# A change to a kernel

A Trainium2 kernel in Tile. Each change is traced through the code before it is run; then its result is given, and at the end why.

## The inputs

From the reference program:

~~~python
D_MODEL = 2048
BATCH = 1
SEQ = 256
DEPTH = 2
GRID_W = 64
HEAD_DIM = 128
N_HEADS = 16
N_KV = 4
GROUP = N_HEADS // N_KV
Q_WIDTH = N_HEADS * HEAD_DIM
KV_WIDTH = N_KV * HEAD_DIM
AXIS_DIM = HEAD_DIM // 2
ROPE_THETA = 10000.0
Q_BLOCK = 128
N_FOURIER_GROUPS = 4
FOURIER_GROUP_DIM = 256
F_WIDTH = N_FOURIER_GROUPS * FOURIER_GROUP_DIM
IN_WIDTH = Q_WIDTH + 2 * KV_WIDTH + F_WIDTH
N_BRANCHES = 2
MEM_TOKENS = 256
X_HEADS = 4
X_HEAD_DIM = 128
X_WIDTH = X_HEADS * X_HEAD_DIM
D_FF = 5632
CONV_WIDTH = 3
EPS = 1e-6
kernel_name = "hybrid_gqa_fourier_memxattn_convffn_encoder"
_drawn_inputs = setup_inputs
def setup_inputs(seed: int = 0) -> dict:
    key = jax.random.key(seed)
    ks = jax.random.split(key, 24)
    L = DEPTH
    def dense(k, shape, fan_in):
        return jax.random.normal(k, shape, jnp.float32) * (fan_in ** -0.5)
    def gain(k, shape):
        return 1.0 + 0.02 * jax.random.normal(k, shape, jnp.float32)
    return {
        'x': jax.random.normal(ks[0], (BATCH, SEQ, D_MODEL), jnp.float32),
        'mem': jax.random.normal(ks[1], (BATCH, MEM_TOKENS, D_MODEL), jnp.float32),
        'mix_pre_g': gain(ks[2], (L, D_MODEL)),
        'w_in': dense(ks[3], (L, D_MODEL, IN_WIDTH), D_MODEL),
        'q_norm_g': gain(ks[4], (L, HEAD_DIM)),
        'k_norm_g': gain(ks[5], (L, HEAD_DIM)),
        'w_attn_o': dense(ks[6], (L, Q_WIDTH, D_MODEL), Q_WIDTH),
        'w_four_o': dense(ks[7], (L, F_WIDTH, D_MODEL), F_WIDTH),
        'w_gate': dense(ks[8], (L, D_MODEL, N_BRANCHES * D_MODEL), D_MODEL),
        'b_gate': 0.01 * jax.random.normal(ks[9], (L, N_BRANCHES * D_MODEL), jnp.float32),
        'w_mix_o': dense(ks[10], (L, D_MODEL, D_MODEL), D_MODEL),
        'mix_post_g': gain(ks[11], (L, D_MODEL)),
        'xa_pre_g': gain(ks[12], (L, D_MODEL)),
        'mem_norm_g': gain(ks[13], (L, D_MODEL)),
        'w_xq': dense(ks[14], (L, D_MODEL, X_WIDTH), D_MODEL),
        'w_xkv': dense(ks[15], (L, D_MODEL, 2 * X_WIDTH), D_MODEL),
        'w_xo': dense(ks[16], (L, X_WIDTH, D_MODEL), X_WIDTH),
        'xa_post_g': gain(ks[17], (L, D_MODEL)),
        'ffn_pre_g': gain(ks[18], (L, D_MODEL)),
        'w_up': dense(ks[19], (L, D_MODEL, 2 * D_FF), D_MODEL),
        'conv_w': dense(ks[20], (L, CONV_WIDTH, 2 * D_FF), CONV_WIDTH),
        'conv_b': 0.01 * jax.random.normal(ks[21], (L, 2 * D_FF), jnp.float32),
        'w_down': dense(ks[22], (L, D_FF, D_MODEL), D_FF),
        'ffn_post_g': gain(ks[23], (L, D_MODEL)),
    }
def setup_inputs(seed=0):
    import zlib
    import numpy as np
    out = dict(_drawn_inputs(seed))
    spreads = {}
    factors = {'q_norm_g': 8.0,
     'k_norm_g': 8.0,
     'b_gate': 8.0,
     'mix_post_g': 2.939,
     'xa_pre_g': 3.614,
     'xa_post_g': 3.38,
     'ffn_pre_g': 2.933,
     'conv_b': 6.088,
     'ffn_post_g': 4.243}
    for name, (base, spread) in spreads.items():
        noise = np.random.default_rng([zlib.crc32(name.encode()), seed]).standard_normal(out[name].shape)
        drawn = base * np.exp(spread * noise) if base else spread * noise
        out[name] = __import__('jax').numpy.asarray(drawn.astype(out[name].dtype))
    for name, factor in factors.items():
        out[name] = (out[name] * factor).astype(out[name].dtype)
    return out
~~~

## The kernel

This version passes the check below.

~~~python
from contextlib import ExitStack
import numpy as np
import concourse.bass as bass
import concourse.tile as tile
from concourse import mybir
from concourse._compat import with_exitstack
F32 = mybir.dt.float32
F32R = mybir.dt.float32r
AF = mybir.ActivationFunctionType
ALU = mybir.AluOpType
AX = mybir.AxisListType
PSUM = bass.MemoryType.PSUM
P = 128
D = 2048
T = 256
L = 2
KT = D // P
NH = 16
NKV = 4
GRP = NH // NKV
DFF = 5632
NQ = 4
QK = DFF // P // NQ
EPS = 1e-6
UW = 2048
HW = 1024
O_MIXPRE, O_MIXPOST, O_XAPRE, O_MEMG, O_XAPOST, O_FFNPRE, O_FFNPOST = range(0, 112, 16)
O_BG, O_CW0, O_CW1, O_CW2, O_CB, O_QG, O_KG, NPAR = 112, 144, 232, 320, 408, 496, 497, 498
C_ID, C_COS, C_SIN, NCON = 0, 128, 384, 640
C_T1, C_CC, C_SC, NDFT = 0, 512, 1024, 1536
@with_exitstack
def encoder(ctx: ExitStack, tc: tile.TileContext, t, out):
    nc = tc.nc
    def pool(name, bufs=1, **kw):
        return ctx.enter_context(tc.tile_pool(name=name, bufs=bufs, **kw))
    cp = pool("const")
    big = pool("big")
    wp = pool("weights", 2)
    t1 = pool("tmp1", 5)
    t2 = pool("tmp2", 5)
    sm = pool("small", 4)
    ps_mm = pool("ps_mm", 4, space=PSUM)
    ps_sc = pool("ps_sc", 2, space=PSUM)
    ps_pt = pool("ps_pt", 1, space=PSUM)
    ps_pv = pool("ps_pv", 1, space=PSUM)
    ones = cp.tile([P, P], F32, tag="ones", name="ones")
    nc.vector.memset(ones, 1.0)
    eps_t = cp.tile([P, 1], F32, tag="eps", name="eps_t")
    nc.vector.memset(eps_t, EPS)
    zero_t = cp.tile([P, 2], F32, tag="zero", name="zero_t")
    nc.vector.memset(zero_t, 0.0)
    con = cp.tile([P, NCON], F32, tag="con", name="con")
    ident = con[:, C_ID : C_ID + P]
    cos_t = con[:, C_COS : C_COS + T]
    sin_t = con[:, C_SIN : C_SIN + T]
    pars = [cp.tile([P, NPAR], F32, tag=f"par{l}", name=f"par{l}") for l in range(L)]
    X = big.tile([P, KT, T], F32, tag="X", name="X")
    def load_x(k, n):
        nc.sync.dma_start(X[:, k : k + n], t["x"][:, k * T : (k + n) * T].rearrange("p (k n) -> p k n", k=n))
    def tmp1(name, dt=F32):
        return t1.tile([P, T], dt, tag="t1", name=name)
    def tmp2(name, dt=F32):
        return t2.tile([P, 2, T], dt, tag="t2", name=name)
    def psum(name):
        return ps_mm.tile([P, 512], F32, tag="mm", name=name)
    def psum_pv(name):
        return ps_pv.tile([P, 512], F32, tag="pv", name=name)
    def psum_pt(name):
        return ps_pt.tile([P, 512], F32, tag="pt", name=name)
    def load(src, n=UW, loads=1):
        w = wp.tile([P, UW], F32, tag="w32", name="w32")
        m = n // loads
        for c in range(0, n, m):
            nc.sync.dma_start(w[:, c : c + m], src[:, c : c + m])
        return w
    class Unit:
        def __init__(self, src, n=UW, w=None):
            self.n = n
            self.w = load(src, n) if w is None else w
            self.parts = []
        def split(self, pieces=None):
            for c in range(HW * len(self.parts), self.n, HW):
                if pieces == 0:
                    break
                pieces = pieces and pieces - 1
                m = min(HW, self.n - c)
                hi = wp.tile([P, HW], F32R, tag="whi", name="whi", bufs=4)
                nc.scalar.copy(hi[:, :m], self.w[:, c : c + m])
                lo = wp.tile([P, HW], F32R, tag="wlo", name="wlo", bufs=4)
                nc.vector.tensor_sub(lo[:, :m], self.w[:, c : c + m], hi[:, :m].bitcast(F32))
                self.parts.append((hi, lo))
        def __call__(self, col, width=P):
            hi, lo = self.parts[col // HW]
            c = col % HW
            return hi[:, c : c + width], lo[:, c : c + width]
    def unit(src, n=UW):
        w = Unit(src, n)
        w.split()
        return w
    def block(ps, w, col, a, first, last):
        hi, lo = w(col)
        nc.tensor.matmul(ps, hi, a, start=first, stop=False, skip_group_check=True)
        nc.tensor.matmul(ps[:, :T], lo, a[:, 0:T], start=False, stop=last, skip_group_check=True)
    def block_merged(ps, w, col, a, first, last):
        hi, lo = w(col)
        for i, (x, y) in enumerate(((hi, a[:, :T]), (hi, a[:, T:]), (lo, a[:, :T]))):
            nc.tensor.matmul(ps[:, :T], x, y, start=first and i == 0, stop=last and i == 2)
    def flat(a, kt):
        return a[:, kt].rearrange("p s n -> p (s n)")
    def ws_chunk(src, A, nkt, name="ws", blk=block, between=None):
        w = unit(src, nkt * P)
        ps = psum(name)
        for k in range(nkt):
            blk(ps, w, k * P, flat(A, k), k == 0, k == nkt - 1)
            if k == 8 and between is not None:
                between()
        return ps
    def ko_ws(src, A, dst):
        w = Unit(src[0])
        w.split(1)
        yield
        w.split()
        yield
        pss = [psum(f"ko{j}") for j in range(4)]
        for g in range(4):
            ahead = unit(src[g + 1]) if g < 3 else None
            yield
            for k in range(4):
                kt = 4 * g + k
                for j in range(4):
                    block_merged(pss[j], w, k * 512 + j * P, flat(A, kt), kt == 0, kt == KT - 1)
            w = ahead
            if g == 3:
                for j in range(4):
                    nc.scalar.copy(dst[j], pss[j][:, :T])
            yield
    def ko_as(src, A, pss, w0=None):
        w = Unit(src[0], w=w0)
        w.split(1)
        yield
        w.split()
        yield
        pss += [psum(f"as{j}") for j in range(2)]
        for g in range(4):
            ahead = unit(src[g + 1]) if g < 3 else None
            yield
            for k in range(4):
                kt = 4 * g + k
                hi, lo = w(k * 512, 512)
                for j in range(2):
                    ah = A[:, kt, 0, j * P : (j + 1) * P]
                    al = A[:, kt, 1, j * P : (j + 1) * P]
                    nc.tensor.matmul(pss[j], ah, hi, start=kt == 0, stop=False)
                    nc.tensor.matmul(pss[j], ah, lo, start=False, stop=False)
                    nc.tensor.matmul(pss[j], al, hi, start=False, stop=kt == KT - 1)
            w = ahead
            yield
    def run(gen):
        for _ in gen:
            pass
    def merge(ps, dst):
        b = tmp1("half")
        nc.scalar.copy(b, ps[:, T : 2 * T])
        nc.vector.tensor_add(dst, ps[:, :T], b)
    def split(src, dst):
        nc.scalar.copy(dst[:, 0], src)
        nc.vector.tensor_sub(dst[:, 1], src, dst[:, 0].bitcast(F32))
    def scaled_split(src, gain, dst):
        nc.scalar.activation(dst[:, 0], src, AF.Copy, scale=gain)
        return nc.vector.scalar_tensor_tensor(
            out=dst[:, 1], in0=src, scalar=gain, in1=dst[:, 0].bitcast(F32), op0=ALU.mult, op1=ALU.subtract
        )
    class Sums:
        def __init__(self, name, ps, ahead):
            self.acc = sm.tile([P, 2, T], F32, tag="acc", name=name, bufs=2)
            self.ps = ps
            self.ahead = ahead
            self.n = self.seen = 0
            self.waiting = []
        def add(self, src):
            pair = len(src.shape) == 3
            if self.n < 2 and not (self.n and pair):
                sq = self.acc if pair else self.acc[:, self.n]
            else:
                sq = tmp2("sq") if pair else tmp1("sq1")
            nc.scalar.activation(sq, src, AF.Square)
            if 1 < self.n < self.ahead:
                acc = self.acc if pair else self.acc[:, self.n % 2]
                nc.gpsimd.tensor_add(acc, acc, sq)
            self.n += 2 if pair else 1
            if self.n == self.ahead:
                nc.gpsimd.tensor_add(self.acc[:, 0], self.acc[:, 0], self.acc[:, 1])
                self.waiting.append((self.acc[:, 0], self.n))
            elif self.n > self.ahead:
                self.waiting += [(sq[:, 0], 1), (sq[:, 1], 1)] if pair else [(sq, 1)]
        def flush(self):
            if self.seen == 0 and self.waiting:
                nc.tensor.matmul(self.ps[:, 0:2], ones, zero_t, start=True, stop=False, skip_group_check=True)
            for a, n in self.waiting:
                self.seen += n
                for j in range(2):
                    nc.tensor.matmul(
                        self.ps[:, j : j + 1],
                        a[:, j * P : (j + 1) * P],
                        ones[:, 0:1],
                        start=False,
                        stop=self.seen == KT,
                        skip_group_check=True,
                    )
            self.waiting = []
    def rstd(ps):
        s = sm.tile([P, 2], F32, tag="std_t", name="std_t")
        root = nc.scalar.activation(s, ps[:, 0:2], AF.Sqrt, scale=1.0 / D, bias=eps_t)
        r = sm.tile([P, 2], F32, tag="rstd_t", name="rstd_t")
        nc.vector.reciprocal(r, s)
        return r, root
    def spread(r, ps):
        n = r.shape[1]
        for j in range(n):
            dg = sm.tile([P, P], F32, tag="dg", name="dg", bufs=2)
            i = nc.vector.tensor_scalar_mul(dg, ident, r[:, j : j + 1])
            nc.tensor.matmul(ps[:, j * P : (j + 1) * P], ones, dg, start=True, stop=True, skip_group_check=True)
        return i
    def rsqrt(v, name):
        shape = list(v.shape)
        r = sm.tile(shape, F32, tag=f"{name}_r", name="r", bufs=1)
        nc.scalar.activation(r, v, AF.Sqrt)
        nc.vector.reciprocal(r, r)
        a = sm.tile(shape, F32, tag=f"{name}_a", name="a", bufs=1)
        nc.vector.scalar_tensor_tensor(out=a, in0=v, scalar=-0.5, in1=r, op0=ALU.mult, op1=ALU.mult)
        nc.vector.tensor_mul(a, a, r)
        nc.vector.scalar_tensor_tensor(out=r, in0=a, scalar=1.5, in1=r, op0=ALU.add, op1=ALU.mult)
        return r
    def sqrt_ahead(src):
        j = sm.tile([P, 1], F32, tag="junk", name="junk")
        nc.scalar.activation(j, src, AF.Sqrt)
    class Pre:
        def __init__(self, sums):
            self.sums = sums
        def tokens(self, eps=False):
            self.sums.flush()
            self.t, _ = rstd(self.sums.ps)
            if eps:
                self.et = sm.tile([P, 2], F32, tag="et", name="et", bufs=2)
                nc.vector.tensor_scalar(
                    self.et, self.sums.ps[:, 0:2], EPS / D, EPS * EPS, op0=ALU.mult, op1=ALU.add
                )
        def everywhere(self):
            ps = self.sums.ps
            spread(self.t, ps[:, T:])
            self.b = sm.tile([P, T], F32, tag="rb", name="rb", bufs=1)
            nc.scalar.copy(self.b, ps[:, T:])
    def post_pre(y, ysum, gains, A, feed, fill=None):
        if fill is not None:
            next(fill)
        if feed is not None:
            next(feed)
        ysum.flush()
        ps = ysum.ps
        rt, root = rstd(ps)
        diag = spread(rt, ps[:, T:])
        if fill is not None:
            next(fill)
        if A is not None:
            sums = Sums("acc_pre", psum_pt("ps_pre"), KT)
        R = ps[:, T:]
        for k in range(0, KT, 2):
            for i in range(2 if k == 0 and A is not None else 1):
                kk = slice(i, i + 1) if k == 0 and A is not None else slice(k, k + 2)
                m = kk.stop - kk.start
                d = tmp2("dx")
                nc.vector.tensor_mul(d[:, :m], y[:, kk], R[:, None, :].to_broadcast([P, m, T]))
                on_pool = k > 0 if A is not None else k % 8 != 2 and k != 14
                (nc.gpsimd if on_pool else nc.vector).tensor_add(X[:, kk], X[:, kk], d[:, :m])
                if k == 0 and i == 0:
                    R = tmp1("rb_post")
                    nc.scalar.copy(R, ps[:, T:])
                if A is not None:
                    for c in range(kk.start, kk.stop):
                        lo = scaled_split(X[:, c], gains[c], A[:, c])
                        if c == 0 or c % 4 == 1 or c % 4 == 3:
                            with tc.issue_after(lo.ins):
                                next(feed)
            if A is not None:
                if k >= 4:
                    sums.add(X[:, k - 4 : k - 2])
                if k == 6 and fill is not None:
                    run(fill)
            else:
                nc.sync.dma_start(out[:, k * T : (k + 2) * T].rearrange("p (k n) -> p k n", k=2), X[:, k : k + 2])
        if A is not None:
            for k in (KT - 4, KT - 2):
                sums.add(X[:, k : k + 2])
        return None if A is None else Pre(sums)
    def att_scores(q, k, qs):
        sc = ps_sc.tile([P, 2, T], F32, tag="sc", name="sc")
        for j in range(2):
            nc.tensor.matmul(sc[:, j], q[:, j * P : (j + 1) * P], k, start=True, stop=True)
        mx = sm.tile([P, 2], F32, tag="mx", name="mx")
        nc.vector.tensor_reduce(mx, sc, axis=AX.X, op=ALU.max)
        nb = sm.tile([P, 2], F32, tag="nb", name="nb")
        nc.vector.scalar_tensor_tensor(out=nb, in0=mx, scalar=-1.0, in1=qs, op0=ALU.mult, op1=ALU.mult)
        e = tmp2("e")
        su = sm.tile([P, 2], F32, tag="su", name="su")
        for j in range(2):
            nc.scalar.activation(
                e[:, j], sc[:, j], AF.Exp, scale=qs[:, j : j + 1], bias=nb[:, j : j + 1], accum_out=su[:, j : j + 1]
            )
        ri = sm.tile([P, 2], F32, tag="ri", name="ri")
        nc.vector.reciprocal(ri, su)
        for j in range(2):
            nc.vector.tensor_scalar_mul(e[:, j], e[:, j], ri[:, j : j + 1])
        return e
    def att_out(h, e, v, o):
        pt = psum_pt("pt").rearrange("p (k n) -> p k n", k=2)
        for kt in range(2):
            for j in range(2):
                nc.tensor.transpose(pt[:, kt, j * P : (j + 1) * P], e[:, j, kt * P : (kt + 1) * P], ident)
        et = tmp2("et")
        nc.scalar.copy(et, pt)
        pv = psum_pv("pv")
        for kt in range(2):
            nc.tensor.matmul(pv[:, :T], v(kt), et[:, kt], start=kt == 0, stop=kt == 1)
        nc.scalar.copy(o[:, h, 0], pv[:, :T])
        nc.vector.tensor_sub(o[:, h, 1], pv[:, :T], o[:, h, 0].bitcast(F32))
    def gains_of(p_, g0):
        return [p_[:, g0 + k : g0 + k + 1] for k in range(KT)]
    def operand(name):
        return big.tile([P, KT, 2, T], F32R, tag="A", name=name)
    sqrt_ahead(eps_t)
    par = pars[0]
    nc.sync.dma_start(par[:, :O_MIXPOST], t["par"][0][:, :O_MIXPOST])
    load_x(0, 2)
    w0 = load(t["w_vu"][0, 0, 0], loads=2)
    load_x(2, 2)
    nc.sync.dma_start(par[:, O_MIXPOST:], t["par"][0][:, O_MIXPOST:])
    A = operand("A_mix")
    pss_v = []
    feed = ko_as(t["w_vu"][0, 0], A, pss_v, w0)
    gains = gains_of(par, O_MIXPRE)
    sums = Sums("acc_x", psum_pt("ps_pre"), KT)
    for k in range(KT):
        if k % 4 == 0 and k < 12:
            load_x(k + 4, 4)
        scaled_split(X[:, k], gains[k], A[:, k])
        if k == 1:
            next(feed)
            next(feed)
        if k % 2:
            sums.add(X[:, k - 1 : k + 1])
            next(feed)
    nc.sync.dma_start(con, t["con"])
    pre = Pre(sums)
    for l in range(1, L):
        nc.sync.dma_start(pars[l], t["par"][l])
    rm_b = rm_t = None
    for l in range(L):
        qkvu = big.tile([P, 32, T], F32, tag="C", name="qkvu")
        q_r, k_r = qkvu[:, 0:16], qkvu[:, 16:20]
        v_s = qkvu[:, 20:24].rearrange("p (k a) n -> p k (a n)", k=2)
        u_s = qkvu[:, 24:32].rearrange("p (k a) n -> p k (a n)", k=2)
        hb = sm.tile([P, 2 * KT], F32, tag="hb", name="hb", bufs=1)
        nc.vector.tensor_scalar_mul(hb, par[:, O_BG : O_BG + 2 * KT], 0.5)
        def token_major(pss, dst):
            for j in range(2):
                nc.scalar.activation(dst(j), pss[j], AF.Copy, scale=pre.t[:, j : j + 1])
        pss = []
        feed = ko_as(t["w_vu"][l, 1], A, pss)
        for _ in range(4):
            next(feed)
        pre.tokens(True)
        token_major(pss_v, lambda j: v_s[:, j])
        run(feed)
        token_major(pss, lambda j: u_s[:, j, 0:512])
        pss = []
        run(ko_as(t["w_vu"][l, 2], A, pss))
        pre.everywhere()
        token_major(pss, lambda j: u_s[:, j, 512:1024])
        def rope(raw, g, dst):
            x2 = tmp2("x2")
            for a, b in ((0, 32), (32, 0), (64, 96), (96, 64)):
                nc.scalar.activation(x2[a : a + 32], raw[b : b + 32], AF.Copy, scale=par[b : b + 32, g : g + 1])
            nc.vector.scalar_tensor_tensor(
                out=dst, in0=raw, scalar=par[:, g : g + 1], in1=cos_t[:, None, :].to_broadcast([P, 2, T]),
                op0=ALU.mult, op1=ALU.mult,
            )
            nc.vector.tensor_mul(x2, x2, sin_t[:, None, :].to_broadcast([P, 2, T]))
            nc.vector.tensor_add(dst, dst, x2)
        def heads(w, i, n, g, dst):
            raw = tmp2("raw")
            for j in range(2):
                merge(ws_chunk(w[j], A, KT, name="qk"), raw[:, j])
                if j == 0:
                    yield
            sq = tmp2("hsq")
            nc.scalar.activation(sq, raw, AF.Square)
            rope(raw, g, dst)
            yield
            ps = psum_pv("ps_h")
            for a in range(2):
                for j in range(2):
                    nc.tensor.matmul(
                        ps[:, 2 * a + j : 2 * a + j + 1],
                        sq[:, a, j * P : (j + 1) * P],
                        ones[:, 0:1],
                        start=True,
                        stop=True,
                    )
            nc.vector.scalar_tensor_tensor(
                out=n[:, i : i + 2],
                in0=ps[:, 0:4].rearrange("p (a j) -> p a j", a=2),
                scalar=1.0 / P,
                in1=pre.et[:, None, :].to_broadcast([P, 2, 2]),
                op0=ALU.mult,
                op1=ALU.add,
            )
        kn = sm.tile([P, NKV, 2], F32, tag="kn", name="kn", bufs=1)
        qs = sm.tile([P, NH, 2], F32, tag="qs", name="qs", bufs=1)
        pairs = [(j, kn, O_KG, k_r, 0) for j in range(0, NKV, 2)] + [(j, qs, O_QG, q_r, NKV) for j in range(0, NH, 2)]
        before = None
        for j, n, g, dst, w0 in pairs:
            this = heads([t["w_qk"][l, w0 + j + i] for i in range(2)], j, n, g, dst[:, j : j + 2])
            next(this)
            if before is not None:
                run(before)
            next(this)
            before = this
            if n is qs and j == 0:
                kn = rsqrt(kn, "kn")
            if n is qs and j in (2, 4):
                i = j - 2
                ps = psum_pt("ps_kn")
                spread(kn[:, i : i + 2].rearrange("p a j -> p (a j)"), ps)
                kk = k_r[:, i : i + 2]
                nc.vector.tensor_mul(kk, kk, ps.rearrange("p (a n) -> p a n", a=2))
        dft = wp.tile([P, UW], F32, tag="w32", name="dft")
        nc.sync.dma_start(dft[:, :NDFT], t["dft"])
        dft_s = dft[:, C_T1 : C_T1 + 2 * T].rearrange("p (k n) -> p k n", k=2)
        dft_c = dft[:, C_CC : C_CC + 2 * T].rearrange("p (k n) -> p k n", k=2)
        dft_n = dft[:, C_SC : C_SC + 2 * T].rearrange("p (k n) -> p k n", k=2)
        F = big.tile([P, 8, 2, T], F32R, tag="F", name="F")
        def tokens(g):
            ab = tmp2("ab")
            ps = psum("dft1")
            for c in range(2):
                for k in range(2):
                    nc.tensor.matmul(
                        ps[:, c * T : (c + 1) * T],
                        u_s[:, k, (2 * g + c) * P : (2 * g + c + 1) * P],
                        dft_s[:, k],
                        start=k == 0,
                        stop=k == 1,
                    )
            nc.scalar.copy(ab.rearrange("p a n -> p (a n)"), ps)
            return ab
        def channels(g, ab):
            for m in range(2):
                ps = psum("dft2")
                for lo, hi, tab2 in ((0, 129, dft_c), (129, 256, dft_n)):
                    for k in range(2):
                        nc.tensor.matmul(
                            ps[:, lo:hi],
                            tab2[:, k, m * P : (m + 1) * P],
                            ab[:, k, lo:hi],
                            start=k == 0,
                            stop=k == 1,
                        )
                even = tmp1("even")
                nc.scalar.copy(even[:, :129], ps[:, :129])
                f = tmp1("f")
                nc.vector.tensor_sub(f[:, 1:128], even[:, 1:128], ps[:, 129:256])
                nc.vector.tensor_add(f[:, 255:128:-1], even[:, 1:128], ps[:, 129:256])
                nc.vector.tensor_copy(f[:, 0:129:128], even[:, 0:129:128])
                split(f, F[:, 2 * g + m])
        ab = [tokens(0)]
        run(before)
        for g in range(1, 4):
            ab.append(tokens(g))
            channels(g - 1, ab[g - 1])
        qs = rsqrt(qs, "qs")
        nc.vector.tensor_scalar_mul(qs, qs, float(P) ** -0.5)
        channels(3, ab[3])
        O = big.tile([P, NH, 2, T], F32R, tag="B", name="O")
        e = [None] * (NH + 1)
        for h in range(NH + 1):
            if h < NH:
                e[h] = att_scores(q_r[:, h], k_r[:, h // GRP], qs[:, h])
            if h:
                j = (h - 1) // GRP
                att_out(h - 1, e[h - 1], lambda kt, j=j: v_s[:, kt, j * P : (j + 1) * P], O)
        M = big.tile([P, KT, 2, T], F32R, tag="C", name="M")
        fw = None
        for c in range(KT):
            gate = []
            for b in range(2):
                g = tmp1("gate")
                merge(ws_chunk(t["w_g"][l, 2 * c + b], A, KT, name="g"), g)
                nc.vector.tensor_mul(g, g, pre.b)
                gate.append(g)
                nc.scalar.activation(g, g, AF.Tanh, scale=0.5, bias=hb[:, b * KT + c : b * KT + c + 1])
            if c % 2 == 0:
                fw = unit(t["w_fo"][l, c // 2])
            ps = psum("f")
            for k in range(8):
                block(ps, fw, (c % 2) * 1024 + k * P, flat(F, k), k == 0, k == 7)
            f = tmp1("fo")
            merge(ps, f)
            nc.vector.scalar_tensor_tensor(out=gate[1], in0=gate[1], scalar=1.0, in1=f, op0=ALU.add, op1=ALU.mult)
            a = tmp1("ao")
            merge(ws_chunk(t["w_ao"][l, c], O, KT, name="a"), a)
            nc.vector.scalar_tensor_tensor(out=gate[0], in0=gate[0], scalar=1.0, in1=a, op0=ALU.add, op1=ALU.mult)
            nc.vector.tensor_add(gate[0], gate[0], gate[1])
            scaled_split(gate[0], 0.5, M[:, c])
        def projected(src, A_in, nkt, per, g_post, between=None):
            y = big.tile([P, KT, T], F32, tag="F", name="y")
            ysum = Sums("acc_y", psum_pv("ps_post"), KT - 4 if per > 1 else KT - 2)
            gains = gains_of(par, g_post)
            raw = None
            for c0 in range(0, KT, per):
                w = unit(src[c0 // per], per * nkt * P)
                for i in range(per):
                    c = c0 + i
                    ps = psum("y")
                    whole = per > 1 or c == KT - 1
                    for k in range(nkt):
                        (block_merged if whole else block)(
                            ps, w, (i * nkt + k) * P, flat(A_in, k), k == 0, k == nkt - 1
                        )
                        if c == KT - 1 and k == 8:
                            ysum.flush()
                    if whole:
                        ysum.add(ps[:, :T])
                        nc.vector.tensor_scalar_mul(y[:, c], ps[:, :T], gains[c])
                    else:
                        if raw is None:
                            raw = tmp2("yraw")
                        r = raw[:, c % 2]
                        merge(ps, r)
                        nc.scalar.activation(y[:, c], r, AF.Copy, scale=gains[c])
                        if c == KT - 2:
                            ysum.add(r)
                        elif c % 2:
                            ysum.add(raw)
                            raw = None
                    if c == 1:
                        sqrt_ahead(ysum.acc[:, 0, 0:1])
                    if between is not None:
                        between(c)
            return y, ysum
        MA = big.tile([P, KT, 2, T], F32R, tag="B", name="MA")
        msum = Sums("acc_m", psum_pt("ps_m"), KT) if l == 0 else None
        held = []
        def memory(c, MA, p_, msum=None):
            if c % 2 == 0:
                m = tmp2("m")
                nc.sync.dma_start(m, t["mem"][:, c * T : (c + 2) * T].rearrange("p (k n) -> p k n", k=2))
                held[:] = [m]
                if msum is not None:
                    msum.add(m)
            scaled_split(held[0][:, c % 2], p_[:, O_MEMG + c : O_MEMG + c + 1], MA[:, c])
        y, ysum = projected(t["w_mo"][l], M, KT, 1, O_MIXPOST, lambda c: memory(c, MA, par, msum))
        if l == 0:
            ps = msum.ps
            msum.flush()
            r, _ = rstd(ps)
            rm_t = cp.tile([P, 2], F32, tag="rm_t", name="rm_t")
            nc.vector.tensor_copy(rm_t, r)
            spread(rm_t, ps[:, T:])
            rm_b = cp.tile([P, T], F32, tag="rm_b", name="rm_b")
            nc.scalar.copy(rm_b, ps[:, T:])
        xb = big.tile([P, 16, T], F32, tag="C", name="xb")
        qx, kx = xb[:, 0:4], xb[:, 4:8]
        vx = xb[:, 8:12].rearrange("p (k a) n -> p k (a n)", k=2)
        def memory_key(src, MA, dst):
            w = unit(src)
            yield
            ps = psum_pt("kx")
            for k in range(KT):
                block(ps, w, k * P, flat(MA, k), k == 0, k == KT - 1)
            yield
            merge(ps, dst)
            nc.vector.tensor_mul(dst, dst, rm_b)
        A = operand("A_xa")
        feed = ko_ws(t["w_xq"][l], A, [qx[:, j] for j in range(4)])
        pre = post_pre(y, ysum, gains_of(par, O_XAPRE), A, feed, memory_key(t["w_xk"][l, 1 if l else 0], MA, kx[:, 1 if l else 0]))
        for j in range(2 if l else 1, 4):
            run(memory_key(t["w_xk"][l, j], MA, kx[:, j]))
        if l:
            nc.scalar.copy(kx[:, 0], kx_next)
        pre.tokens()
        qsx = sm.tile([P, 2], F32, tag="qsx", name="qsx")
        nc.vector.tensor_scalar_mul(qsx, pre.t, float(P) ** -0.5)
        ex = [att_scores(qx[:, h], kx[:, h], qsx) for h in range(4)]
        pss = []
        run(ko_as(t["w_xv"][l], MA, pss))
        for j in range(2):
            nc.scalar.activation(vx[:, j], pss[j], AF.Copy, scale=rm_t[:, j : j + 1])
        OX = big.tile([P, 4, 2, T], F32R, tag="A", name="OX")
        for h in range(4):
            att_out(h, ex[h], lambda kt, h=h: vx[:, kt, h * P : (h + 1) * P], OX)
        y, ysum = projected(t["w_xo"][l], OX, 4, 4, O_XAPOST)
        A = operand("A_ff")
        first = [tmp2("up0"), tmp2("up1")]
        first = [first[j // 2][:, j % 2] for j in range(4)]
        feed = ko_ws(t["w_up_ko"][l], A, first)
        pre = post_pre(y, ysum, gains_of(par, O_FFNPRE), A, feed)
        def conv(u, c, name):
            nc.vector.tensor_mul(u, u, pre.b)
            r = tmp1(name)
            nc.scalar.activation(
                r, u, AF.Identity, scale=par[:, O_CW1 + c : O_CW1 + c + 1], bias=par[:, O_CB + c : O_CB + c + 1]
            )
            nc.vector.scalar_tensor_tensor(
                out=r[:, 1:T], in0=u[:, 0 : T - 1], scalar=par[:, O_CW0 + c : O_CW0 + c + 1], in1=r[:, 1:T],
                op0=ALU.mult, op1=ALU.add,
            )
            nc.vector.scalar_tensor_tensor(
                out=r[:, 0 : T - 1], in0=u[:, 1:T], scalar=par[:, O_CW2 + c : O_CW2 + c + 1], in1=r[:, 0 : T - 1],
                op0=ALU.mult, op1=ALU.add,
            )
            return r
        NC = DFF // P
        G = [None] * NQ
        def up(c):
            qt, i = divmod(c, QK)
            if i == 0:
                G[qt] = big.tile([P, QK, 2, T], F32R, tag="C" if qt % 2 == 0 else "B", name="G")
            r = []
            for b in range(2):
                if c < 2:
                    u = first[2 * c + b]
                else:
                    u = tmp1("u")
                    ps = third[b] if c == 2 else ws_chunk(t["w_up"][l, 2 * (c - 2) + b], A, KT, name="up")
                    merge(ps, u)
                r.append(conv(u, b * NC + c, "cv"))
            nc.scalar.activation(r[0], r[0], AF.Gelu_apprx_tanh)
            nc.vector.tensor_mul(r[0], r[0], r[1])
            split(r[0], G[qt][:, i])
        third = [ws_chunk(t["w_up"][l, 0], A, KT, name="up")]
        pre.tokens()
        third.append(ws_chunk(t["w_up"][l, 1], A, KT, name="up"))
        pre.everywhere()
        MA_next = None
        AHEAD = 1
        done = 0
        y = None
        for qt in range(NQ):
            until = min(NC, (qt + 1) * QK + (AHEAD if qt + 1 < NQ else 0))
            for c in range(done, until):
                up(c)
            done = until
            if qt == 0:
                y = big.tile([P, KT, T], F32, tag="F", name="yf")
            if qt == NQ - 1:
                ysum = Sums("acc_f", psum_pv("ps_post"), KT - 2)
                gains = gains_of(par, O_FFNPOST)
            for c in range(KT):
                last = qt == NQ - 1 and c == KT - 1
                ps = ws_chunk(
                    t["w_dn"][l, qt, c], G[qt], QK, "dn", block_merged if last else block, ysum.flush if last else None
                )
                if qt == 0:
                    merge(ps, y[:, c])
                elif last:
                    nc.vector.tensor_add(y[:, c], y[:, c], ps[:, :T])
                else:
                    nc.vector.tensor_add(y[:, c], y[:, c], ps[:, :T])
                    nc.vector.tensor_add(y[:, c], y[:, c], ps[:, T:])
                if qt == NQ - 1:
                    if l + 1 < L:
                        if c == 0:
                            MA_next = big.tile([P, KT, 2, T], F32R, tag="C", name="MA_next")
                        memory(c, MA_next, pars[l + 1])
                    if c == 3:
                        sqrt_ahead(ysum.acc[:, 0, 0:1])
                    if c >= KT - 2:
                        ysum.add(y[:, c])
                        nc.scalar.activation(y[:, c], y[:, c], AF.Copy, scale=gains[c])
                    elif c % 2:
                        ysum.add(y[:, c - 1 : c + 1])
                        for i in (c - 1, c):
                            nc.scalar.activation(y[:, i], y[:, i], AF.Copy, scale=gains[i])
        if l + 1 < L:
            A = operand("A_mix")
            pss_v = []
            feed = ko_as(t["w_vu"][l + 1, 0], A, pss_v)
            kx_next = cp.tile([P, T], F32, tag="kx_next", name="kx_next")
            fill = memory_key(t["w_xk"][l + 1, 0], MA_next, kx_next)
            pre = post_pre(y, ysum, gains_of(pars[l + 1], O_MIXPRE), A, feed, fill)
            par = pars[l + 1]
        else:
            post_pre(y, ysum, None, None, None)
def _units(w, order, k0, nk):
    k, n = w.shape
    v = w.reshape(k // P, P, n // P, P)[k0 : k0 + nk]
    v = v.transpose(2, 1, 0, 3)
    if order is not None:
        v = v[order]
    return np.ascontiguousarray(v).reshape(v.shape[0], P, nk * P)
def _packed(w, nk, per):
    u = _units(w, None, 0, nk)
    return np.ascontiguousarray(u.reshape(-1, per, P, nk * P).transpose(0, 2, 1, 3)).reshape(-1, P, per * nk * P)
def _outer(w):
    k, n = w.shape
    v = w.reshape(4, 4, P, n // 512, 512).transpose(3, 0, 2, 1, 4)
    return np.ascontiguousarray(v).reshape(n // 512, 4, P, 2048)
def _cols(v):
    return np.ascontiguousarray(v.reshape(-1, P).T)
def _fm(x):
    return np.ascontiguousarray(x.T.reshape(KT, P, T).transpose(1, 0, 2)).reshape(P, KT * T)
def _constants():
    c = np.zeros((P, NCON), np.float32)
    d = np.zeros((P, NDFT), np.float32)
    c[:, C_ID : C_ID + P] = np.eye(P, dtype=np.float32)
    inv = (1.0 / (np.float32(10000.0) ** (np.arange(0, 64, 2, dtype=np.float32) / np.float32(64)))).astype(np.float32)
    tok = np.arange(T)
    pos = np.stack([tok // 64, tok % 64]).astype(np.float32)
    for half in range(2):
        ang = (inv[:, None] * pos[half][None, :]).astype(np.float32).astype(np.float64)
        for part in range(2):
            p0 = half * 64 + part * 32
            c[p0 : p0 + 32, C_COS : C_COS + T] = np.cos(ang)
            c[p0 : p0 + 32, C_SIN : C_SIN + T] = np.sin(ang) * (-1.0 if part == 0 else 1.0)
    n = np.arange(T)
    ang = 2.0 * np.pi * ((n[:, None] * n[None, :]) % T) / T
    s = np.concatenate([np.cos(ang)[:, :129], np.sin(ang)[:, 1:128]], axis=1)
    for col, m in ((C_T1, s), (C_CC, np.cos(ang) / T), (C_SC, np.sin(ang) / T)):
        d[:, col : col + 2 * T] = m.reshape(2, P, T).transpose(1, 0, 2).reshape(P, 2 * T)
    return c, d
def _layout(i):
    NC = DFF // P
    a = {"x": _fm(i["x"][0]), "mem": _fm(i["mem"][0])}
    a["con"], a["dft"] = _constants()
    par = np.zeros((L, P, NPAR), np.float32)
    st = {k: [] for k in ("w_vu", "w_qk", "w_g", "w_fo", "w_ao", "w_mo", "w_xk", "w_xv", "w_xq", "w_xo", "w_up_ko", "w_up", "w_dn")}
    pairs = [b * NC + c for c in range(NC) for b in range(2)]
    for l in range(L):
        for o, n in (
            (O_MIXPRE, "mix_pre_g"), (O_MIXPOST, "mix_post_g"), (O_XAPRE, "xa_pre_g"), (O_MEMG, "mem_norm_g"),
            (O_XAPOST, "xa_post_g"), (O_FFNPRE, "ffn_pre_g"), (O_FFNPOST, "ffn_post_g"), (O_BG, "b_gate"),
            (O_CB, "conv_b"), (O_QG, "q_norm_g"), (O_KG, "k_norm_g"),
        ):
            v = _cols(i[n][l])
            par[l, :, o : o + v.shape[1]] = v
        for j, o in enumerate((O_CW0, O_CW1, O_CW2)):
            par[l, :, o : o + 2 * NC] = _cols(i["conv_w"][l, j])
        w = i["w_in"][l]
        st["w_vu"].append(_outer(w[:, 2560:]))
        st["w_qk"].append(_units(w[:, :2560], list(range(16, 20)) + list(range(16)), 0, KT))
        st["w_g"].append(_units(i["w_gate"][l], [b * KT + c for c in range(KT) for b in range(2)], 0, KT))
        st["w_fo"].append(_packed(i["w_four_o"][l], 8, 2))
        st["w_ao"].append(_units(i["w_attn_o"][l], None, 0, KT))
        st["w_mo"].append(_units(i["w_mix_o"][l], None, 0, KT))
        st["w_xk"].append(_units(i["w_xkv"][l][:, :512], None, 0, KT))
        st["w_xv"].append(_outer(i["w_xkv"][l][:, 512:])[0])
        st["w_xq"].append(_outer(i["w_xq"][l])[0])
        st["w_xo"].append(_packed(i["w_xo"][l], 4, 4))
        w = i["w_up"][l]
        first = np.concatenate([w[:, c * P : (c + 1) * P] for c in pairs[:4]], axis=1)
        st["w_up_ko"].append(_outer(first)[0])
        st["w_up"].append(_units(w, pairs[4:], 0, KT))
        st["w_dn"].append(np.stack([_units(i["w_down"][l], None, q * QK, QK) for q in range(NQ)]))
    a["par"] = par
    for k, v in st.items():
        a[k] = np.stack(v)
    return a
def kernel(**inputs):
    import concourse.bacc as bacc
    from concourse.bass_utils import run_bass_kernel_spmd
    arrays = _layout({k: np.asarray(v) for k, v in inputs.items()})
    nc = bacc.Bacc("TRN2", target_bir_lowering=False, num_devices=1)
    t = {
        k: nc.dram_tensor(f"in_{k}", v.shape, mybir.dt.from_np(v.dtype), kind="ExternalInput").ap()
        for k, v in arrays.items()
    }
    out = nc.dram_tensor("out", (P, KT * T), F32, kind="ExternalOutput").ap()
    with tile.TileContext(nc) as tc:
        encoder(tc, t, out)
    r = run_bass_kernel_spmd(nc, [{f"in_{k}": v for k, v in arrays.items()}], core_ids=[0])
    got = r.results[0]["out"]
    return np.ascontiguousarray(got.reshape(P, KT, T).transpose(1, 0, 2).reshape(D, T).T).reshape(1, T, D)
~~~

## The check

Each version is built for the chip and then run in the instruction-level simulator with its race detector on. The run must end, and the outputs must be finite and agree with the reference within bounds. A version can fail by a data race, a semaphore race, a deadlock, NaN or inf, wrong values, a read of memory that it has not written, or a refusal by the build. The simulator fills memory that was never written with NaN and refuses most reads of bytes that still belong to an earlier tile. Tile gives a tile its slot at its first write; tiles of one tag take their slots in the order in which the code first writes them, while other ready work may be reordered; a deadlock over slots is found when the kernel is built.

## Change 1, to the kernel above

~~~diff
--- before.py
+++ after.py
@@ -53,6 +53,7 @@
     ident = con[:, C_ID : C_ID + P]
     cos_t = con[:, C_COS : C_COS + T]
     sin_t = con[:, C_SIN : C_SIN + T]
+    mk = cp.tile([P, 2, T], F32, tag="mk", name="mk")
     pars = [cp.tile([P, NPAR], F32, tag=f"par{l}", name=f"par{l}") for l in range(L)]
     X = big.tile([P, KT, T], F32, tag="X", name="X")
     def load_x(k, n):
@@ -67,27 +68,22 @@
         return ps_pv.tile([P, 512], F32, tag="pv", name=name)
     def psum_pt(name):
         return ps_pt.tile([P, 512], F32, tag="pt", name=name)
-    def load(src, n=UW, loads=1):
-        w = wp.tile([P, UW], F32, tag="w32", name="w32")
-        m = n // loads
-        for c in range(0, n, m):
-            nc.sync.dma_start(w[:, c : c + m], src[:, c : c + m])
+    def load(src, n=HW):
+        w = wp.tile([P, HW], F32, tag="w32", name="w32", bufs=4)
+        nc.sync.dma_start(w[:, :n], src)
         return w
     class Unit:
-        def __init__(self, src, n=UW, w=None):
-            self.n = n
-            self.w = load(src, n) if w is None else w
+        def __init__(self, src, n=UW):
+            self.cuts = [(c, min(HW, n - c)) for c in range(0, n, HW)]
+            self.loaded = [load(src[:, c : c + m], m) for c, m in self.cuts]
             self.parts = []
-        def split(self, pieces=None):
-            for c in range(HW * len(self.parts), self.n, HW):
-                if pieces == 0:
-                    break
-                pieces = pieces and pieces - 1
-                m = min(HW, self.n - c)
+        def split(self, pieces=2):
+            i = len(self.parts)
+            for (_, m), w in list(zip(self.cuts, self.loaded))[i : i + pieces]:
                 hi = wp.tile([P, HW], F32R, tag="whi", name="whi", bufs=4)
-                nc.scalar.copy(hi[:, :m], self.w[:, c : c + m])
+                nc.scalar.copy(hi[:, :m], w[:, :m])
                 lo = wp.tile([P, HW], F32R, tag="wlo", name="wlo", bufs=4)
-                nc.vector.tensor_sub(lo[:, :m], self.w[:, c : c + m], hi[:, :m].bitcast(F32))
+                nc.vector.tensor_sub(lo[:, :m], w[:, :m], hi[:, :m].bitcast(F32))
                 self.parts.append((hi, lo))
         def __call__(self, col, width=P):
             hi, lo = self.parts[col // HW]
@@ -135,7 +131,7 @@
                     nc.scalar.copy(dst[j], pss[j][:, :T])
             yield
     def ko_as(src, A, pss, w0=None):
-        w = Unit(src[0], w=w0)
+        w = w0 or Unit(src[0])
         w.split(1)
         yield
         w.split()
@@ -171,8 +167,8 @@
             out=dst[:, 1], in0=src, scalar=gain, in1=dst[:, 0].bitcast(F32), op0=ALU.mult, op1=ALU.subtract
         )
     class Sums:
-        def __init__(self, name, ps, ahead):
-            self.acc = sm.tile([P, 2, T], F32, tag="acc", name=name, bufs=2)
+        def __init__(self, name, ps, ahead, acc=None):
+            self.acc = acc if acc is not None else sm.tile([P, 2, T], F32, tag="acc", name=name, bufs=1)
             self.ps = ps
             self.ahead = ahead
             self.n = self.seen = 0
@@ -331,7 +327,7 @@
     par = pars[0]
     nc.sync.dma_start(par[:, :O_MIXPOST], t["par"][0][:, :O_MIXPOST])
     load_x(0, 2)
-    w0 = load(t["w_vu"][0, 0, 0], loads=2)
+    w0 = Unit(t["w_vu"][0, 0, 0])
     load_x(2, 2)
     nc.sync.dma_start(par[:, O_MIXPOST:], t["par"][0][:, O_MIXPOST:])
     A = operand("A_mix")
@@ -433,11 +429,10 @@
                 spread(kn[:, i : i + 2].rearrange("p a j -> p (a j)"), ps)
                 kk = k_r[:, i : i + 2]
                 nc.vector.tensor_mul(kk, kk, ps.rearrange("p (a n) -> p a n", a=2))
-        dft = wp.tile([P, UW], F32, tag="w32", name="dft")
-        nc.sync.dma_start(dft[:, :NDFT], t["dft"])
-        dft_s = dft[:, C_T1 : C_T1 + 2 * T].rearrange("p (k n) -> p k n", k=2)
-        dft_c = dft[:, C_CC : C_CC + 2 * T].rearrange("p (k n) -> p k n", k=2)
-        dft_n = dft[:, C_SC : C_SC + 2 * T].rearrange("p (k n) -> p k n", k=2)
+        dft_s, dft_t = load(t["dft"][:, C_T1:C_CC], 2 * T), load(t["dft"][:, C_CC:NDFT], 4 * T)
+        dft_s = dft_s[:, : 2 * T].rearrange("p (k n) -> p k n", k=2)
+        dft_c = dft_t[:, : 2 * T].rearrange("p (k n) -> p k n", k=2)
+        dft_n = dft_t[:, 2 * T :].rearrange("p (k n) -> p k n", k=2)
         F = big.tile([P, 8, 2, T], F32R, tag="F", name="F")
         def tokens(g):
             ab = tmp2("ab")
@@ -548,7 +543,7 @@
                         between(c)
             return y, ysum
         MA = big.tile([P, KT, 2, T], F32R, tag="B", name="MA")
-        msum = Sums("acc_m", psum_pt("ps_m"), KT) if l == 0 else None
+        msum = Sums("acc_m", psum_pt("ps_m"), KT, mk) if l == 0 else None
         held = []
         def memory(c, MA, p_, msum=None):
             if c % 2 == 0:
@@ -566,7 +561,7 @@
             rm_t = cp.tile([P, 2], F32, tag="rm_t", name="rm_t")
             nc.vector.tensor_copy(rm_t, r)
             spread(rm_t, ps[:, T:])
-            rm_b = cp.tile([P, T], F32, tag="rm_b", name="rm_b")
+            rm_b = mk[:, 0]
             nc.scalar.copy(rm_b, ps[:, T:])
         xb = big.tile([P, 16, T], F32, tag="C", name="xb")
         qx, kx = xb[:, 0:4], xb[:, 4:8]
@@ -685,7 +680,7 @@
             A = operand("A_mix")
             pss_v = []
             feed = ko_as(t["w_vu"][l + 1, 0], A, pss_v)
-            kx_next = cp.tile([P, T], F32, tag="kx_next", name="kx_next")
+            kx_next = mk[:, 1]
             fill = memory_key(t["w_xk"][l + 1, 0], MA_next, kx_next)
             pre = post_pre(y, ysum, gains_of(pars[l + 1], O_MIXPRE), A, feed, fill)
             par = pars[l + 1]
~~~

### Trace

1. The hunks, in order.
 - Adds `mk`, a [P, 2, T] F32 tile in pool `const`, 2 KiB per partition.
 - `load` now fills one [P, HW] tile of tag `w32`, with `bufs=4` instead of 2 tiles of [P, UW].
 - `Unit` cuts its source into pieces of at most 1024 columns, and `split` walks those pieces.
 - `ko_as` takes `w0` as a ready `Unit`.
 - `Sums` accepts an outside `acc`; otherwise tag `acc` has one slot instead of two.
 - The preamble builds `w0 = Unit(t["w_vu"][0, 0, 0])`.
 - The dft table goes into two `w32` tiles.
 - `msum` accumulates in `mk`; `rm_b = mk[:, 0]`; `kx_next = mk[:, 1]`.

2. Piece arithmetic of `Unit`. For n = 2048, `cuts` is (0, 1024), (1024, 1024). For the down projection, n = 11 × 128 = 1408 gives (0, 1024), (1024, 384). No caller passes more than 2048, so there are at most two pieces.
 - `split(1)` takes pieces [0:1]; the following `split()` has i = 1 and takes [1:3], which is the second piece. `unit` calls `split()` with i = 0 and takes both.
 - Each part reads `w[:, :m]`, exactly the columns that `load` wrote by `w[:, :n]` with n = m.
 - A lookup such as col = 1280 (k = 10 of the down projection) gives part 1, c = 256, to 384: inside the written 384 columns. A 512-wide lookup at col 1536 gives part 1, 512 to 1024. No unwritten byte is read.

3. Does `w = w0 or Unit(src[0])` choose wrongly? `Unit` defines `__init__`, `split` and `__call__` only, so an instance is true. The later loop `for j, n, g, dst, w0 in pairs` rebinds `w0`, but the first generator already holds its own argument, and later `ko_as` calls pass none. The only caller that used `loads=` is the changed line. `self.n` of `Unit` has no reader left. Source slices `src[:, c : c + m]` of [P, 2048] match the destination shape.

4. Can the four `w32` slots deadlock? A unit formerly held one 8 KiB slot of two until both pieces were split; it now holds two 4 KiB slots of four, and each is released after its own copy and subtraction.
 - Preamble: `w0` takes two slots. The two `next(feed)` at k = 1 split both pieces, and the next in the same trip builds the unit of `src[1]` in the other two.
 - In `post_pre`, `next(fill)` loads and splits two pieces, then `next(feed)` loads two and splits one. The held piece is split on the next `next(feed)`.
 - The order of `whi` and `wlo` first writes is the same, and a load waits for the split of a piece four places earlier. That split belongs to the unit two back, which is traced earlier, and it needs only part of what the old release needed. No new cycle arises.

5. The dft tables. `load(t["dft"][:, C_T1:C_CC], 2 * T)` moves 512 columns; the second call moves columns 512 to 1536, 1024 in all, into a 1024-column tile. `dft_c` is columns 0 to 512 of it (source C_CC = 512), `dft_n` columns 512 to 1024 (source C_SC = 1024). Both match.
 - The two tiles hold two slots until `channels(3, ab[3])`. The one generator run between, `run(before)`, has already passed both its `ws_chunk` calls, so it loads no weight. The gate loads that follow have two other slots, and all dft readers are traced before them.

6. Is one `acc` slot enough? Each pair of successive owners is checked for a reader traced after the next owner's first write.
 - `acc_x` to `acc_y` of `w_mo`: `pre.tokens(True)` flushes `acc_x` long before `projected`. At l = 0 the memory sums would overlap `acc_y`, but they now live in `mk`.
 - `acc_y` to `acc_pre`: in `post_pre`, `ysum.flush()` comes before the first `sums.add`, at k = 4. By then `R` and the X values depend on those same matmuls, so the slot wait adds no backward edge. `sqrt_ahead(ysum.acc[:, 0, 0:1])` is inside `projected`, also earlier.
 - `acc_pre` of the cross attention to `acc_y` of `w_xo`: `pre.tokens()` stands before `projected(t["w_xo"][l], ...)`.
 - `acc_pre` of the FFN to `acc_f`: `pre.tokens()` stands between the two `third` chunks; `acc_f` is first written in the last quarter.
 - `acc_f` to the next `acc_pre`: flushed at k = 8 of the last chunk, where the pair sum is waiting since n = 14, and again at the start of `post_pre`.
 - The next mixing `acc_pre` is flushed in `pre.tokens(True)` of layer 1, before that layer's `acc_y`.
 The lifetimes are disjoint in code order.

7. `mk` as accumulator. At c = 0 of `w_mo`, `msum.add(m)` has n = 0 and a pair, so the Square writes all of `mk`. At c = 2 to 14 the `gpsimd.tensor_add` adds pairs into it; at n = 16 `mk[:, 0]` gains `mk[:, 1]`. Then `msum.flush()` has the ones-matmuls read `mk[:, 0]`, `rstd` reads their PSUM, and `spread` follows.

8. `rm_b = mk[:, 0]` overwrites the accumulator. Is its last reader done? `nc.scalar.copy(rm_b, ps[:, T:])` reads the spread result, which depends on `rm_t`, on the root, and on every flush matmul; Tile also orders the write behind the earlier reads of this tile. No later `Sums` receives `mk`: at l = 1 `msum` is None. So `mk[:, 0]` keeps the memory factor for `memory_key` in both layers.

9. `kx_next = mk[:, 1]`. After the reduction at n = 16 nobody reads the second half as a sum. `merge(ps, dst)` writes it wholly at the end of layer 0, then `tensor_mul(dst, dst, rm_b)` reads both halves and writes the second only; input and output halves are disjoint. All SBUF inputs start at partition 0, so the quadrant warning in the Trainium skill's VectorE page is not touched. Layer 1 reads it by `nc.scalar.copy(kx[:, 0], kx_next)`. It has no other writer, and pool `const` never reuses its slot.

10. Operands and space. GpSimd adds touch only SBUF, as the Trainium skill's PSUM page requires. Space per partition: `w32` 16 KiB before and after; `mk` adds 2 KiB; `rm_b` and `kx_next` drop 1 KiB each; `acc` drops 2 KiB. The total falls by 2 KiB.

11. Forecast. No place shows a fault. The riskiest new access is the single `acc` slot together with `mk[:, 0]` being overwritten by `rm_b`; the first closes with `ysum.flush()` and `pre.tokens()` preceding each next first write, the second with the copy's dependence on `msum.flush()`. The version is expected to build, finish and agree.

Verdict before the run: it passes the check (chance of passing: 94 in 100).

### Result

The version passed the check.

## Why change 1 passed

A near version deadlocked:

~~~text
DeadlockException: Deadlock detected!
Tile acc_y_5307 (needed by I-5412, InstActivation from kernel.py::181) is waiting for a slot of tag 'acc' of pool 'small' (bufs=1); all of that tag's slots are held by acc_m_5304.
Tile sq_5691 (needed by I-5692, InstActivation from kernel.py::181) is waiting for a slot of tag 't2' of pool 'tmp2' (bufs=5); all of that tag's slots are held by m_5689, sq_5523, sq_5634, yraw_5353, yraw_5684.
Tile y_5984 (needed by I-5985, InstMatmult from kernel.py::97) is waiting for a slot of tag 'mm' of pool 'ps_mm' (bufs=4); all of that tag's slots are held by y_5762, y_5819, y_5873, y_5930.
[cut]
~~~

From that version to this one (the hunks that bear on the fault; 4 others are left out):

~~~diff
--- before.py
+++ after.py
@@ -54,4 +54,5 @@
     cos_t = con[:, C_COS : C_COS + T]
     sin_t = con[:, C_SIN : C_SIN + T]
+    mk = cp.tile([P, 2, T], F32, tag="mk", name="mk")
     pars = [cp.tile([P, NPAR], F32, tag=f"par{l}", name=f"par{l}") for l in range(L)]
     X = big.tile([P, KT, T], F32, tag="X", name="X")
@@ -167,6 +168,6 @@
         )
     class Sums:
-        def __init__(self, name, ps, ahead):
-            self.acc = sm.tile([P, 2, T], F32, tag="acc", name=name, bufs=1)
+        def __init__(self, name, ps, ahead, acc=None):
+            self.acc = acc if acc is not None else sm.tile([P, 2, T], F32, tag="acc", name=name, bufs=1)
             self.ps = ps
             self.ahead = ahead
@@ -543,5 +544,5 @@
             return y, ysum
         MA = big.tile([P, KT, 2, T], F32R, tag="B", name="MA")
-        msum = Sums("acc_m", psum_pt("ps_m"), KT) if l == 0 else None
+        msum = Sums("acc_m", psum_pt("ps_m"), KT, mk) if l == 0 else None
         held = []
         def memory(c, MA, p_, msum=None):
~~~

With one slot for tag `acc`, the risk is `projected(t["w_mo"][l], ...)` in layer 0, where two sums are open at once.

At c = 0, `memory` calls `msum.add(m)`. At c = 1, `ysum.add(raw)` makes the first write of `acc_y`. `msum.flush()` comes only after `projected` returns.

Here `Sums("acc_m", psum_pt("ps_m"), KT, mk)` puts the memory sum in the `const` tile `mk`, so `acc_y` gets the slot. The other owners of the tag are flushed before the next owner's first write.

The near version kept `Sums("acc_m", psum_pt("ps_m"), KT)` with `bufs=1`. Its message has `acc_y_5307` waiting while `acc_m_5304` holds the slot. `acc_m` is free only after the later `msum.add` calls. Those need `t2` tiles, and that tag is full, `yraw_5353` among its holders, likely the first pair, whose Square waits for `acc_y`. The `mm` line follows from the same stall.

The rule, that a tile keeps its slot until its last traced access, comes from the code's order and the message. `rm_b = mk[:, 0]` is safe too: the copy depends on every flush matmul.

On a chip. No chip run of this version is shown, and a pass in the simulator leaves that open.

The trace in hindsight. The forecast was right. Step 6 decided it, with "At l = 0 the memory sums would overlap `acc_y`, but they now live in `mk`"; the near version's message shows that overlap as the deadlock. Steps 7 to 9 then closed the reuse of `mk` as `rm_b` and `kx_next`. Step 9 has one false clause, "input and output halves are disjoint": in `tensor_mul(dst, dst, rm_b)` the first input is the output half itself, and only `rm_b` is disjoint from it; the product is in place, element on element, so no harm follows. Step 5 also holds one tile too long: the tile of `dft_s` is last read by `tokens(3)`, and only the other dft tile lasts until `channels(3, ab[3])`. The recount agrees: 1408 = 1024 + 384, and the space falls by 2 KiB. The pass settles, for the build and the simulator, the four `w32` slots and the two dft tiles.

To carry over. When a tag drops to one slot, list every pair of tiles of that tag whose lifetimes overlap in code order, callbacks inside a loop included, and check that one of each pair has storage of its own, or that the older tile's last access can run before the next owner's first write.
